# A change to a kernel

A Trainium2 kernel in Tile. Each change is traced through the code before it is run; then its result is given, and at the end why.

## The inputs

From the reference program:

~~~python
D_MODEL = 1024
BATCH = 1
SEQ = 1024
DEPTH = 1
DEC_BATCH = 1
DEC_SEQ = 2048
PAST_LEN = 128
GRID_W = 64
NA_HEADS = 8
NA_HEAD_DIM = 64
NA_WIDTH = NA_HEADS * NA_HEAD_DIM
WIN_R = 8
WIN_C = 16
Q_BLOCK_C = 16
K_BLOCK_C = 32
DN_HEADS = 4
DN_HEAD_DIM = 128
DN_WIDTH = DN_HEADS * DN_HEAD_DIM
CONV_K = 5
CHUNK = 64
N_DIR = 2
EPS = 1e-6
PROJ_SIZES = (3 * NA_WIDTH, NA_WIDTH, 3 * DN_WIDTH, DN_WIDTH, N_DIR * DN_HEADS, N_DIR * DN_HEADS, D_MODEL, D_MODEL)
D_IN = 3 * NA_WIDTH + NA_WIDTH + 3 * DN_WIDTH + DN_WIDTH + 2 * N_DIR * DN_HEADS + 2 * D_MODEL
kernel_name = "hybrid_natten_gdn_encoder"
_drawn_inputs = setup_inputs
def setup_inputs(seed: int = 0) -> dict:
    key = jax.random.key(seed)
    ks = jax.random.split(key, 14)
    nrm = jax.random.normal
    x_prompt = nrm(ks[0], (BATCH, SEQ, D_MODEL), jnp.float32)
    x_sample = nrm(ks[1], (DEC_BATCH, DEC_SEQ, D_MODEL), jnp.float32)
    norm_g = 1.0 + 0.02 * nrm(ks[2], (DEPTH, D_MODEL), jnp.float32)
    w_in = nrm(ks[3], (DEPTH, D_MODEL, D_IN), jnp.float32) * D_MODEL ** -0.5
    attn_q_norm_g = 1.0 + 0.02 * nrm(ks[4], (DEPTH, NA_HEAD_DIM), jnp.float32)
    attn_k_norm_g = 1.0 + 0.02 * nrm(ks[5], (DEPTH, NA_HEAD_DIM), jnp.float32)
    attn_rpb = 0.02 * nrm(ks[6], (DEPTH, NA_HEADS, 2 * WIN_R - 1, 2 * WIN_C - 1), jnp.float32)
    dn_conv_w = nrm(ks[7], (DEPTH, CONV_K, 3 * DN_WIDTH), jnp.float32) * CONV_K ** -0.5
    dn_a_log = jnp.log(jax.random.uniform(ks[8], (DEPTH, N_DIR, DN_HEADS), jnp.float32, minval=1.0, maxval=16.0))
    dt = jnp.exp(jax.random.uniform(ks[9], (DEPTH, N_DIR, DN_HEADS), jnp.float32,
                                    minval=math.log(1e-3), maxval=math.log(1e-1)))
    dn_dt_bias = dt + jnp.log(-jnp.expm1(-dt))
    dn_norm_g = 1.0 + 0.02 * nrm(ks[10], (DEPTH, DN_HEAD_DIM), jnp.float32)
    w_branch_a = nrm(ks[11], (DEPTH, NA_WIDTH, D_MODEL), jnp.float32) * NA_WIDTH ** -0.5
    w_branch_b = nrm(ks[12], (DEPTH, DN_WIDTH, D_MODEL), jnp.float32) * DN_WIDTH ** -0.5
    w_out = nrm(ks[13], (DEPTH, D_MODEL, D_MODEL), jnp.float32) * D_MODEL ** -0.5
    return {"x_prompt": x_prompt, "x_sample": x_sample, "norm_g": norm_g, "w_in": w_in,
            "attn_q_norm_g": attn_q_norm_g, "attn_k_norm_g": attn_k_norm_g, "attn_rpb": attn_rpb,
            "dn_conv_w": dn_conv_w, "dn_a_log": dn_a_log, "dn_dt_bias": dn_dt_bias, "dn_norm_g": dn_norm_g,
            "w_branch_a": w_branch_a, "w_branch_b": w_branch_b, "w_out": w_out}
def setup_inputs(seed=0):
    import zlib
    import numpy as np
    out = dict(_drawn_inputs(seed))
    spreads = {}
    factors = {'norm_g': 5.43,
     'attn_q_norm_g': 8.0,
     'attn_k_norm_g': 8.0,
     'attn_rpb': 112.337,
     'dn_norm_g': 23.926}
    for name, (base, spread) in spreads.items():
        noise = np.random.default_rng([zlib.crc32(name.encode()), seed]).standard_normal(out[name].shape)
        drawn = base * np.exp(spread * noise) if base else spread * noise
        out[name] = __import__('jax').numpy.asarray(drawn.astype(out[name].dtype))
    for name, factor in factors.items():
        out[name] = (out[name] * factor).astype(out[name].dtype)
    return out
~~~

## The kernel

This version passes the check below. Parts that the changes do not touch are left out, as marked.

~~~python
from contextlib import ExitStack
import numpy as np
import concourse.bass as bass
import concourse.tile as tile
from concourse import bass_isa, mybir
F32 = mybir.dt.float32
F16 = mybir.dt.float16
BF16 = mybir.dt.bfloat16
I32 = mybir.dt.int32
AF = mybir.ActivationFunctionType
ALU = mybir.AluOpType
AX = mybir.AxisListType
PSUM = bass.MemoryType.PSUM
DRAM = bass.MemoryType.DRAM
MUL, ADD, SUB, MAX, MIN = ALU.mult, ALU.add, ALU.subtract, ALU.max, ALU.min
D = 1024
EPS = 1e-6
NEG = -1e30
SEQS = (("s", 2048), ("p", 1024))
BLK = 512
NB = 6
QA, KA, VA, ZA, QB, KB, VB, ZB, BA, GA, GB = 0, 512, 1024, 1536, 2048, 2560, 3072, 3584, 4096, 4112, 5136
# ... lines 23 to 32 left out
class K:
    pass
def emit(nc, tc, x_prompt, x_sample, norm_g, w_in, attn_q_norm_g, attn_k_norm_g, attn_rpb, dn_conv_w, dn_a_log,
         dn_dt_bias, dn_norm_g, w_branch_a, w_branch_b, w_out, cst, y_prompt, y_sample, dbg=None, stop=None):
    dbg = dbg or {}
    V, S, G, T, SY = nc.vector, nc.scalar, nc.gpsimd, nc.tensor, nc.sync
    win = w_in[0]
    def pool(name, bufs=1, side=None, space=None):
# ... lines 41 to 43 left out
        if side is not None:
            kw["side"] = side
# ... lines 46 to 49 left out
    p_dr, dr = pool("dr", space=DRAM)
    p_cp, cp = pool("cp")
    ident = cp.tile([128, 128], F32, name="ident")
    SY.dma_start(ident, cst[:, 0:128])
    pg = cp.tile([128, 1], F32, name="pg")
    def pow2(m, p, s, k):
        V.tensor_scalar_max(m, m, 1e-30)
        V.tensor_scalar(p.bitcast(I32), m.bitcast(I32), 0x7F800000, None, op0=ALU.bitwise_and)
        V.tensor_scalar(s.bitcast(I32), p.bitcast(I32), -1.0, float((254 + k) << 23), op0=MUL, op1=ADD)
    def rpow(out, in_, halves, n):
        G.tensor_tensor(out, in_, halves[:, 0:1].to_broadcast([128, n]), op=ALU.pow)
    mhalf = cp.tile([128, 1], F32, name="mhalf")
    G.memset(mhalf, -0.5)
    def wprep(wst_pool, sm, src, hi, lo, tag="xt", bufs=3):
        n = src.shape[1]
        kt = src.shape[0] // 128
        st = wst_pool.tile([128, kt, n], F32, name="wst", tag=tag, bufs=bufs)
        SY.dma_start(st, src.rearrange("(k p) c -> p k c", p=128))
        m = sm.tile([128, 1], F32, name="wm")
        V.tensor_reduce(m, st.rearrange("p k c -> p (k c)"), axis=AX.X, op=MAX, apply_absolute_value=True)
        m2 = sm.tile([128, 1], F32, name="wm2")
        G.partition_all_reduce(m2, m, 128, bass_isa.ReduceOp.max)
        p = sm.tile([128, 1], F32, name="wp_")
        s = sm.tile([128, 1], F32, name="ws_")
        pow2(m2, p, s, 14)
        S.activation(hi, st, AF.Identity, scale=s)
        V.scalar_tensor_tensor(lo, in0=st, scalar=s, in1=hi, op0=MUL, op1=SUB)
        return p
    def gemm(ps, whi, wlo, hh, hl, kt=8, c0=0, c1=128, t0=0, t1=512):
        for k in range(kt):
            T.matmul(ps, whi[:, k, c0:c1], hh[:, k, t0:t1], start=(k == 0), stop=False)
            T.matmul(ps, whi[:, k, c0:c1], hl[:, k, t0:t1], start=False, stop=False)
            T.matmul(ps, wlo[:, k, c0:c1], hh[:, k, t0:t1], start=False, stop=(k == kt - 1))
    hdr = [dr.tile([128, 2, 8 * BLK], F16, name=f"hdr{b}") for b in range(NB)]
    obd = [dr.tile([512, BLK], F32, name=f"obd{b}") for b in range(NB)]
    blk_src = [x_sample[0, BLK * b:BLK * b + BLK, :] for b in range(4)] + \
              [x_prompt[0, BLK * b:BLK * b + BLK, :] for b in range(2)]
    stk = []
    def opn(*a, **k):
        q, t = pool(*a, **k)
# ... lines 90 to 137 stand in the diff
    T.transpose(cw_ps[:, :60], cwr, ident[:60, :60])
    cw = dcp.tile([128, 60], F32, name="cw")
    V.tensor_copy(cw, cw_ps[:, :60])
    dng = dcp.tile([128, 1], F32, name="dng")
    SY.dma_start(dng, dn_norm_g[0].rearrange("(p o) -> p o", o=1))
    nal = dcp.tile([128, 8], F32, name="nal")
    SY.dma_start(nal, dn_a_log.rearrange("o d h -> o (d h)").to_broadcast([128, 8]))
    S.activation(nal, nal, AF.Exp)
    V.tensor_scalar_mul(nal, nal, -1.0)
    dtb = dcp.tile([128, 8], F32, name="dtb")
    SY.dma_start(dtb, dn_dt_bias.rearrange("o d h -> o (d h)").to_broadcast([128, 8]))
    def fscale(p, name):
        f = dcp.tile([128, 1], F32, name=name)
# ... lines 151 to 193 stand in the diff
        V.tensor_scalar_add(z, e, 2.0)
        V.reciprocal(z, z)
        V.tensor_tensor(z, z, e, op=MUL)
        V.tensor_tensor(w, z, z, op=MUL)
        V.tensor_scalar_mul(q, w, 1.0 / 17)
        for n in (15, 13, 11, 9, 7, 5, 3):
            V.scalar_tensor_tensor(q, in0=q, scalar=1.0 / n, in1=w, op0=ADD, op1=MUL)
        V.scalar_tensor_tensor(q, in0=q, scalar=1.0, in1=z, op0=ADD, op1=MUL)
# ... lines 202 to 214 stand in the diff
        S.activation(egc, gc, AF.Exp)
        V.tensor_scalar_mul(negc, egc, -1.0)
        S.activation(egl, gl, AF.Exp)
        V.tensor_tensor(beg, gl, gc, op=SUB)
        S.activation(beg, beg, AF.Exp)
        V.tensor_tensor(beg, beg, beta, op=MUL)
        pr = ps_tr.tile([128, 128], F32, name="pr", tag="tr")
# ... lines 222 to 260 stand in the diff
        S.activation(a2, raw[:, 0:BLK], AF.Identity, scale=cw[:, g:g + 1])
        th = wk.tile([128, 4, 128], F32, name="tap", tag="th")
# ... lines 263 to 320 stand in the diff
        pn = ps_tr.tile([128, 4, 8], F32, name="pn", tag="tr")
        for c in range(4):
            T.matmul(pn[:, c, :], sq[:, c, :], ones, start=True, stop=True)
        r = wk.tile([128, 4], F32, name="rqk", bufs=4)
# ... lines 325 to 331 stand in the diff
            SY.dma_start(row[:, d], src[None, :, :].to_broadcast([128, 4, 128]))
        for d in range(2):
            for c in range(4):
                G.tensor_scalar(DT[:, d, c, :], row[:, d, c, :], tb.gc[:, 4 * bi + c, 4 * d + h:4 * d + h + 1], 0.0,
# ... lines 336 to 341 stand in the diff
                c = 2 * c2 + j
                T.matmul(gq[:, j].rearrange("p a b -> p (a b)"), o.KQ[:, c, 0, :],
                         o.KQ[:, c].rearrange("p a b -> p (a b)"), start=True, stop=True)
            for j in range(2):
                c = 2 * c2 + j
                for d in range(2):
                    V.scalar_tensor_tensor(o.P[:, d, c, :], in0=gq[:, j, 0, :],
                                           scalar=tb.nbeta[:, 4 * bi + c, 4 * d + h:4 * d + h + 1],
# ... lines 350 to 360 stand in the diff
        X = wk.tile([128, 32, 32], F32, name="X", bufs=1)
        YT = wk.tile([128, 1024], F32, name="YT", bufs=1)
        X1 = YT.rearrange("p (a b) -> p a b", a=32)
        for par in range(2):
            SY.dma_start(X[32 * par:32 * par + 32].rearrange("p r k -> p (r k)"),
                         ed[0].rearrange("c b r k -> (c b) (r k)"))
            SY.dma_start(X1[64 + 32 * par:64 + 32 * par + 32].rearrange("p r k -> p (r k)"),
                         ed[1].rearrange("c b r k -> (c b) (r k)"))
        V.tensor_copy(X[64:128], X1[64:128].rearrange("p r k -> p k r"))
        V.memset(X.rearrange("p r k -> p (r k)")[:, 0:1024:33], 1.0)
        yf, tmp = YT[:, 0:512], YT[:, 512:1024]
        Y = yf.rearrange("p (a b) -> p a b", a=16)
# ... lines 373 to 383 stand in the diff
                SY.dma_start(rd[d].rearrange("c b (r2 two) k -> two (c b) r2 k", two=2)[par], Y[p0:p0 + 32])
        RR = wk.tile([128, 2, 512], F32, name="RR", tag="YT", bufs=1)
# ... lines 386 to 391 stand in the diff
                Pd = (Rt, Rc)[d][:, d, 4 * bi:4 * bi + 4, :]
                Qd = (Rc, Rt)[d][:, d, 4 * bi:4 * bi + 4, :]
                E = o.P[:, d]
                sl = lambda b: slice(32 * b, 32 * b + 32)
                for b in range(4):
# ... lines 397 to 403 stand in the diff
                for (a, b) in pairs:
                    S.activation(Z[sl(b)], lv[sl(b), 0], AF.Copy)
                for (a, b) in pairs:
                    for c in range(4):
                        mm32(lv[sl(a), 1, c, :], Z[sl(b), c, :], Pd[sl(b), c, :], b, a)
                qa, qb = pairs[0] if d == 0 else pairs[1]
                for c in range(4):
# ... lines 411 to 416 stand in the diff
                Q6 = Q64[bi]
                V.tensor_copy(Q6[sl(qa), :, ca:ca + 32], Qd[sl(qa)])
# ... lines 419 to 487 stand in the diff
        G.tensor_scalar(a, a, 1.0 / 128, EPS, op0=MUL, op1=ADD)
# ... lines 489 to 570 stand in the diff
        for b in range(NB):
            SY.dma_start(dbg["obn"][b], obd[b])
    if stop == "D":
        close(p_cp)
        close(p_dr)
        return
    oad = [dr.tile([512, BLK], F32, name=f"oad{b}") for b in range(NB)]
    szd = [dr.tile([512, BLK], F32, name=f"szd{b}") for b in range(NB)]
    hr = opn("hr", side="right")
    nw = opn("nw", bufs=2)
    nk = opn("nk", bufs=1)
    wk = opn("nwk", bufs=2)
    sm = opn("nsm", bufs=4)
    ps_mm = opn("n_mm", bufs=2, space=PSUM)
    ps_S = opn("n_S", bufs=2, space=PSUM)
    ps_T = opn("n_T", bufs=2, space=PSUM)
    ps_O = opn("n_O", bufs=2, space=PSUM)
    H = []
    for b in range(NB):
        hh = hr.tile([128, 8, BLK], F16, name=f"rh{b}")
        hl = hr.tile([128, 8, BLK], F16, name=f"rl{b}")
        SY.dma_start(hh.rearrange("p k t -> p (k t)"), hdr[b][:, 0])
        SY.dma_start(hl.rearrange("p k t -> p (k t)"), hdr[b][:, 1])
        H.append((hh, hl))
    gq2, gk2 = sm.tile([128, 1], F32, name="gq2"), sm.tile([128, 1], F32, name="gk2")
# ... lines 596 to 599 left out
    V.scalar_tensor_tensor(gg, in0=gq2, scalar=0.125, in1=gk2, op0=MUL, op1=MUL)
    ga, gb_ = sm.tile([128, 1], F32, name="ga"), sm.tile([128, 1], F32, name="gb_")
    V.scalar_tensor_tensor(ga, in0=gg, scalar=-1.0, in1=gg, op0=MUL, op1=MAX)
    G.partition_all_reduce(gb_, ga, 128, bass_isa.ReduceOp.max)
    V.tensor_scalar_max(gb_, gb_, 2.0 ** -10)
    pq, iq = nk.tile([128, 1], F32, name="pq"), nk.tile([128, 1], F32, name="iq")
    pow2(gb_, pq, iq, 0)
    V.tensor_tensor(gg, gg, iq, op=MUL)
# ... lines 608 to 612 left out
    ud = dr.tile([48, 120, 32], F32, name="ud")
# ... lines 614 to 617 left out
    for ct, off in enumerate((0, -8, -16)):
        for ci in range(16):
            w0 = (max(ci - 8, 0), ci, min(8 + ci, 16))[ct]
            d0 = w0 + off - ci + 15
            SY.dma_start(ud[16 * ct + ci, :, w0:w0 + 16], rp[:, d0:d0 + 16])
    def bias_tile(h, rt):
# ... lines 624 to 626 left out
        for ri in range(8):
            if rt == 0:
                rs = max(ri - 4, 0)
# ... lines 630 to 635 left out
            src = ud.rearrange("(t i) r k -> i t (r k)", t=3)[:, :, 32 * (15 * h + dr0):32 * (15 * h + dr0 + 8)]
# ... lines 637 to 642 left out
    def z_weights(c, tag):
        hi = nw.tile([128, 8, 128], F16, name="zh")
        lo = nw.tile([128, 8, 128], F16, name="zl")
# ... lines 646 to 653 left out
        S.activation(th, pz, AF.Tanh, scale=hf)
        V.scalar_tensor_tensor(th, in0=th, scalar=1.0, in1=pz, op0=ADD, op1=MUL)
        return th
    row0 = (0, 8, 16, 24, 32, 40)
    for hp_ in range(4):
# ... lines 659 to 670 left out
        V.scalar_tensor_tensor(fo, in0=zw[2], scalar=2.0 ** 20, in1=fs[2], op0=MUL, op1=MUL)
        qh, ql, kh, kl = (nk.tile([128, 3072], F16, name=n) for n in ("qh", "ql", "kh", "kl"))
        vd = dr.tile([48, 64, 256], F16, name=f"vd{hp_}")
        for b in range(NB):
            hh, hl = H[b]
            pq4 = ps_T.tile([128, BLK], F32, name="pq4", tag="T")
            pk4 = ps_T.tile([128, BLK], F32, name="pk4", tag="T")
            for t in range(4):
                ts = slice(128 * t, 128 * t + 128)
                pp = ps_mm.tile([128, 384], F32, name="ppn", tag="mm")
# ... lines 681 to 688 left out
                ss = sm.tile([128, 4], F32, name="ssn")
# ... lines 690 to 711 left out
        for rt, bl in enumerate(((0, 4), (1, 2), (3, 5))):
# ... lines 713 to 716 left out
            for b in bl:
# ... lines 718 to 721 left out
                for cb in range(4):
# ... lines 723 to 725 left out
                    for j in range(nch):
                        src = vd[kr + 4 * j:kr + 4 * j + 4, kc:kc + 32, :]
                        SY.dma_start(vw[:, j, :], src)
                    Os = wk.tile([128, 128], F32, name="Os")
                    for hd in range(2):
# ... lines 731 to 739 left out
                        nm = sm.tile([128, 1], F32, name="nm")
# ... lines 741 to 758 left out
                        rs = sm.tile([128, 1], F32, name="rsn")
# ... lines 760 to 763 left out
                ot = wk.tile([128, BLK], F32, name="otn")
# ... lines 765 to 784 left out
    TB = 256
    pw = opn("pw")
    wk = opn("pwk", bufs=2)
    sm = opn("psm", bufs=4)
# ... lines 789 to 791 left out
    def absmax(srcs, name):
        m = sm.tile([128, len(srcs)], F32, name="am")
        for i, src in enumerate(srcs):
# ... lines 795 to 799 left out
        V.tensor_reduce(m1, m, axis=AX.X, op=MAX)
        m2 = sm.tile([128, 1], F32, name="am2")
# ... lines 802 to 809 left out
        S.activation(hi, st, AF.Identity, scale=s)
        V.scalar_tensor_tensor(lo, in0=st, scalar=s, in1=hi, op0=MUL, op1=SUB)
# ... lines 812 to 833 left out
    V.tensor_tensor(fab, pab, po_, op=MUL)
    V.tensor_scalar_mul(fab, fab, 2.0 ** (-1 + 26 - 42))
    srcs = [(x_sample[0], y_sample[0], TB * i) for i in range(8)] + [(x_prompt[0], y_prompt[0], TB * i) for i in range(4)]
    for i, (xs, ys, t0) in enumerate(srcs):
        b, o0 = i // 2, TB * (i % 2)
        cs = slice(o0, o0 + TB)
        hh = wk.tile([128, 8, TB], F16, name="phh")
        hl = wk.tile([128, 8, TB], F16, name="phl")
# ... lines 842 to 844 left out
        ob = wk.tile([128, 4, TB], F32, name="ob", bufs=1)
# ... lines 846 to 848 left out
        G.tensor_tensor(ob, ob, sz, op=MUL)
# ... lines 850 to 854 left out
        m2 = sm.tile([128, 1], F32, name="om2")
        G.partition_all_reduce(m2, m1, 128, bass_isa.ReduceOp.max)
        pp, sp_ = sm.tile([128, 1], F32, name="opp"), sm.tile([128, 1], F32, name="osp")
        pow2(m2, pp, sp_, 14)
        fo = sm.tile([128, 1], F32, name="ofo")
        V.tensor_tensor(fo, pp, fab, op=MUL)
# ... lines 861 to 867 left out
        mh = wk.tile([128, 8, TB], F16, name="mh")
        ml = wk.tile([128, 8, TB], F16, name="ml")
# ... lines 870 to 917 left out
~~~

## The check

Each version is built for the chip and then run in the instruction-level simulator with its race detector on. The run must end, and the outputs must be finite and agree with the reference within bounds. A version can fail by a data race, a semaphore race, a deadlock, NaN or inf, wrong values, a read of memory that it has not written, or a refusal by the build. The simulator fills memory that was never written with NaN and refuses most reads of bytes that still belong to an earlier tile. Tile gives a tile its slot at its first write; tiles of one tag take their slots in the order in which the code first writes them, while other ready work may be reordered; a deadlock over slots is found when the kernel is built.

## Change 1, to the kernel above

~~~diff
--- before.py
+++ after.py
@@ -90,48 +90,44 @@
         stk.append(q)
         return t
     dcp = opn("dcp")
-    wdp = opn("wdp", bufs=3)
+    wdp = opn("wdp", bufs=4)
     slot = opn("slot", bufs=6)
     wk = opn("wk", bufs=2)
     sm = opn("sm", bufs=4)
     ps_mm = opn("ps_mm", bufs=2, space=PSUM)
-    ps_tr = opn("ps_tr", bufs=1, space=PSUM)
+    ps_tr = opn("ps_tr", bufs=2, space=PSUM)
     ps_lv = opn("ps_lv", bufs=1, space=PSUM)
-    ps_sc = opn("ps_sc", bufs=4, space=PSUM)
+    ps_sc = opn("ps_sc", bufs=3, space=PSUM)
     hp = opn("hp", bufs=2, side="right")
     mask = dcp.tile([128, 2, 128], F32, name="mask")
     SY.dma_start(mask.rearrange("p a b -> p (a b)"), cst[:, 128:384])
     ones = dcp.tile([128, 8], F32, name="ones")
     G.memset(ones, 1.0)
     gs = dcp.tile([128, 1], F32, name="gs")
-    def gain(first):
-        grow = wk.tile([128, D], F32, name="grow", tag="xt", bufs=3)
-        SY.dma_start(grow, norm_g.to_broadcast([128, D]))
-        if first:
-            gm = sm.tile([128, 1], F32, name="gm")
-            V.tensor_reduce(gm, grow, axis=AX.X, op=MAX, apply_absolute_value=True)
-            pow2(gm, pg, gs, 0)
-        G.tensor_scalar(grow, grow, gs, 512.0, op0=MUL, op1=MUL)
-        return grow
-    def hprep_rows(src, n, hh, hl, t0, grow):
-        xt = wk.tile([128, D], F32, name="xt", tag="xt", bufs=3)
-        SY.dma_start(xt[:n], src)
+    grow = dcp.tile([128, D], F32, name="grow")
+    SY.dma_start(grow, norm_g.to_broadcast([128, D]))
+    gm = sm.tile([128, 1], F32, name="gm")
+    V.tensor_reduce(gm, grow, axis=AX.X, op=MAX, apply_absolute_value=True)
+    pow2(gm, pg, gs, 0)
+    V.tensor_scalar(grow, grow, gs, 512.0, op0=MUL, op1=MUL)
+    def hprep_rows(src, hh, hl, t0):
+        xt = wk.tile([128, D], F32, name="xt", tag="xt")
+        SY.dma_start(xt, src)
         jk = wk.tile([128, D], BF16, name="jk", tag="th")
         ss = sm.tile([128, 1], F32, name="ss")
-        S.activation(jk[:n], xt[:n], AF.Square, accum_out=ss[:n])
+        S.activation(jk, xt, AF.Square, accum_out=ss)
         rs = sm.tile([128, 1], F32, name="rs")
-        G.tensor_scalar(ss[:n], ss[:n], 1.0 / D, EPS, op0=MUL, op1=ADD)
-        G.tensor_tensor(rs[:n], ss[:n], mhalf[:n], op=ALU.pow)
-        G.tensor_scalar(xt[:n], xt[:n], rs[:n], 1.0, op0=MUL, op1=MUL)
-        G.tensor_tensor(xt[:n], xt[:n], grow[:n], op=MUL)
+        G.tensor_scalar(ss, ss, 1.0 / D, EPS, op0=MUL, op1=ADD)
+        G.tensor_tensor(rs, ss, mhalf, op=ALU.pow)
+        V.scalar_tensor_tensor(xt, in0=xt, scalar=rs, in1=grow, op0=MUL, op1=MUL)
         for half in range(2):
-            pt = ps_tr.tile([128, 4, 128], F32, name="pt", tag="tr")
+            pt = ps_mm.tile([128, 4, 128], F32, name="pt", tag="mm")
             for j in range(4):
                 k = 4 * half + j
-                T.transpose(pt[:, j, :n], xt[:n, 128 * k:128 * k + 128], ident[:n, :n])
-            S.activation(hh[:, 4 * half:4 * half + 4, t0:t0 + n], pt[:, :, :n], AF.Copy)
-            V.tensor_tensor(hl[:, 4 * half:4 * half + 4, t0:t0 + n], pt[:, :, :n],
-                            hh[:, 4 * half:4 * half + 4, t0:t0 + n], op=SUB)
+                T.transpose(pt[:, j, :], xt[:, 128 * k:128 * k + 128], ident)
+            S.activation(hh[:, 4 * half:4 * half + 4, t0:t0 + 128], pt, AF.Copy)
+            V.tensor_tensor(hl[:, 4 * half:4 * half + 4, t0:t0 + 128], pt,
+                            hh[:, 4 * half:4 * half + 4, t0:t0 + 128], op=SUB)
     cwr = wk.tile([60, 128], F32, name="cwr", tag="gr", bufs=1)
     SY.dma_start(cwr, dn_conv_w[0].rearrange("t (g p) -> (t g) p", p=128))
     cw_ps = ps_tr.tile([128, 512], F32, name="cw_ps", tag="tr")
@@ -151,43 +147,41 @@
         V.tensor_scalar(f, p, pg, 2.0 ** -23, op0=MUL, op1=MUL)
         return f
     wba = [dcp.tile([128, 8, 16], F16, name=f"wba{i}") for i in range(2)]
-    pba = wprep(wk, sm, win[:, BA:BA + 16], wba[0], wba[1], tag="wba", bufs=1)
-    fba = dcp.tile([128, 1], F32, name="fba")
+    fba = fscale(wprep(wk, sm, win[:, BA:BA + 16], wba[0], wba[1], tag="gr", bufs=1), "fba")
     wd, fd = {}, {}
     Q64 = [dcp.tile([128, 4, 64], F32, name=f"Q64{i}") for i in range(2)]
     for q6 in Q64:
         G.memset(q6, 0.0)
-    halo = dcp.tile([128, 12, 2], F32, name="halo")
-    SS = [[None, None] for _ in range(4)]
-    def load_w(u, h, pi):
+    def load_w(h, pi):
         w = wdp.tile([128, 2, 8, 128], F16, name="wd")
-        if u["name"] == "s0":
-            c = (QB, KB, VB)[pi] + 128 * h
-            fd[h, pi] = fscale(wprep(wk, sm, win[:, c:c + 128], w[:, 0], w[:, 1]), f"fd{h}{pi}")
-            wd[h, pi] = dr.tile([128, 2048], F16, name=f"wdd{h}{pi}")
-            SY.dma_start(wd[h, pi], w.rearrange("p a k c -> p (a k c)"))
-        else:
-            SY.dma_start(w.rearrange("p a k c -> p (a k c)"), wd[h, pi])
-        return w[:, 0], w[:, 1]
-    units = [dict(name="s0", blks=(0, 1), first=True, last=False),
-             dict(name="s1", blks=(2, 3), first=False, last=True),
-             dict(name="p", blks=(4, 5), first=True, last=True)]
-    def tables(u, hb):
-        pb = ps_mm.tile([128, 8, 16], F32, name="pb", tag="mm")
-        for c in range(8):
-            hh, hl = hb[c // 4]
-            gemm_tok(pb[:, c, :], wba, hh, hl, 128 * (c % 4))
-        ba = wk.tile([128, 8, 16], F32, name="ba", bufs=1)
-        S.activation(ba, pb, AF.Identity, scale=fba)
+        c = (QB, KB, VB)[pi] + 128 * h
+        fd[h, pi] = fscale(wprep(wk, sm, win[:, c:c + 128], w[:, 0], w[:, 1], tag="xt", bufs=2), f"fd{h}{pi}")
+        wd[h, pi] = w[:, 0], w[:, 1]
+    def gemm_tok(ps, w, hh, hl, t0):
+        for k in range(8):
+            T.matmul(ps, hh[:, k, t0:t0 + 128], w[0][:, k, :], start=(k == 0), stop=False)
+            T.matmul(ps, hh[:, k, t0:t0 + 128], w[1][:, k, :], start=False, stop=False)
+            T.matmul(ps, hl[:, k, t0:t0 + 128], w[0][:, k, :], start=False, stop=(k == 7))
+    ba = dcp.tile([128, 8, 16], F32, name="ba")
+    tabs = []
+    def raw_tables(b, hb):
+        pb = ps_mm.tile([128, 4, 16], F32, name="pb", tag="mm")
+        for c in range(4):
+            gemm_tok(pb[:, c, :], wba, *hb, 128 * c)
+        S.activation(ba[:, 4 * (b % 2):4 * (b % 2) + 4, :], pb, AF.Identity, scale=fba)
+    def tables(u):
         be, al = ba[:, :, 0:8], ba[:, :, 8:16]
-        def tl(name, bufs=2):
+        def tl(name, bufs=3):
             return wk.tile([128, 8, 8], F32, name=name, bufs=bufs)
         t = K()
         beta, nbeta = tl("beta"), tl("nbeta")
         S.activation(beta, be, AF.Tanh, scale=0.5)
         V.tensor_scalar(beta, beta, 0.5, 0.5, op0=MUL, op1=ADD)
         V.tensor_scalar_mul(nbeta, beta, -1.0)
-        xa, e, z, w, q = tl("xa", 1), tl("e", 1), tl("z", 1), tl("w", 1), tl("q_", 1)
+        tmp = wk.tile([128, 8, 128], F32, name="tmp", tag="xt")
+        tri = tmp[:, 0:3]
+        SY.dma_start(tri.rearrange("p a b -> p (a b)"), cst[:, 384:768])
+        xa, e, z, w, q, gl = (tmp[:, 3 + i // 2].rearrange("p (i a b) -> p i a b", i=2, a=8)[:, i % 2] for i in range(6))
         V.tensor_tensor(xa, al, dtb[:, None, :].to_broadcast([128, 8, 8]), op=ADD)
         V.scalar_tensor_tensor(e, in0=xa, scalar=-1.0, in1=xa, op0=MUL, op1=MAX)
         S.activation(e, e, AF.Exp, scale=-1.0)
@@ -202,13 +196,11 @@
         V.tensor_scalar(q, q, 2.0, 0.0, op0=MUL, op1=ADD)
         V.scalar_tensor_tensor(q, in0=xa, scalar=0.0, in1=q, op0=MAX, op1=ADD)
         V.tensor_tensor(q, q, nal[:, None, :].to_broadcast([128, 8, 8]), op=MUL)
-        tri = wk.tile([128, 3, 128], F32, name="tri", tag="xt", bufs=3)
-        SY.dma_start(tri.rearrange("p a b -> p (a b)"), cst[:, 384:768])
         pc = ps_tr.tile([128, 2, 8, 8], F32, name="pc", tag="tr")
         T.matmul(pc[:, 0, :, 0:4], tri[:, 0, :], q[:, :, 0:4], start=True, stop=True)
         T.matmul(pc[:, 0, :, 4:8], tri[:, 1, :], q[:, :, 4:8], start=True, stop=True)
         T.matmul(pc[:, 1, :, :], tri[:, 2, :], q, start=True, stop=True)
-        gc, gl = tl("gc"), tl("gl", 1)
+        gc = tl("gc")
         V.tensor_copy(gc, pc[:, 0])
         V.tensor_copy(gl, pc[:, 1])
         egc, negc, egl, beg = tl("egc"), tl("negc"), tl("egl"), tl("beg")
@@ -222,39 +214,28 @@
         T.transpose(pr[:64, :], gc.rearrange("p a b -> p (a b)"), ident)
         gr = wk.tile([64, 128], F32, name="gr", tag="gr", bufs=1)
         V.tensor_copy(gr, pr[:64, :])
-        gd = dr.tile([8, 8, 128], F32, name=f"gd{u['name']}")
+        gd = dr.tile([8, 8, 128], F32, name=f"gd{u}")
         SY.dma_start(gd.rearrange("c e t -> (c e) t"), gr)
         t.beta, t.nbeta, t.gc, t.egc, t.negc, t.egl, t.beg, t.gd = beta, nbeta, gc, egc, negc, egl, beg, gd
-        return t
-    def gemm_tok(ps, w, hh, hl, t0):
-        for k in range(8):
-            T.matmul(ps, hh[:, k, t0:t0 + 128], w[0][:, k, :], start=(k == 0), stop=False)
-            T.matmul(ps, hh[:, k, t0:t0 + 128], w[1][:, k, :], start=False, stop=False)
-            T.matmul(ps, hl[:, k, t0:t0 + 128], w[0][:, k, :], start=False, stop=(k == 7))
-    def project(u, h, pi, hb, mini):
-        g = pi * 4 + h
-        hi, lo = load_w(u, h, pi)
-        rr = []
-        for bi in range(2):
-            r = wk.tile([128, BLK + 4], F32, name="raw", bufs=4)
+        tabs.append(t)
+    FIRST, LAST = (0, 4), (3, 5)
+    raws = {}
+    def project(h, b, hb):
+        for pi in (1, 0, 2):
+            r = wk.tile([128, BLK + 4], F32, name=f"raw{pi}")
             pp = ps_mm.tile([128, BLK], F32, name="pp", tag="mm")
-            gemm(pp, hi, lo, *hb[bi])
+            gemm(pp, *wd[h, pi], *hb)
             S.activation(r[:, 2:BLK + 2], pp, AF.Identity, scale=fd[h, pi])
-            rr.append(r)
-        G.tensor_copy(rr[0][:, BLK + 2:BLK + 4], rr[1][:, 2:4])
-        G.tensor_copy(rr[1][:, 0:2], rr[0][:, BLK:BLK + 2])
-        if u["first"]:
-            G.memset(rr[0][:, 0:2], 0.0)
-        else:
-            G.tensor_copy(rr[0][:, 0:2], halo[:, g, :])
-        if u["last"]:
-            G.memset(rr[1][:, BLK + 2:BLK + 4], 0.0)
-        else:
-            G.tensor_copy(halo[:, g, :], rr[1][:, BLK:BLK + 2])
-            pp = ps_mm.tile([128, 2], F32, name="ppm", tag="mm")
-            gemm(pp, hi, lo, mini[0], mini[1], t1=2)
-            S.activation(rr[1][:, BLK + 2:BLK + 4], pp, AF.Identity, scale=fd[h, pi])
-        return rr
+            if b in FIRST:
+                G.memset(r[:, 0:2], 0.0)
+            else:
+                o = raws[h, b - 1, pi]
+                G.tensor_copy(o[:, BLK + 2:BLK + 4], r[:, 2:4])
+                G.tensor_copy(r[:, 0:2], o[:, BLK:BLK + 2])
+            if b in LAST:
+                G.memset(r[:, BLK + 2:BLK + 4], 0.0)
+            raws[h, b, pi] = r
+            yield
     def conv_silu(raw, g, dst):
         acc = wk.tile([128, 4, 128], F32, name="acc")
         a2 = acc.rearrange("p c t -> p (c t)")
@@ -263,58 +244,56 @@
         t2 = th.rearrange("p c t -> p (c t)")
         S.activation(t2, raw[:, 1:1 + BLK], AF.Identity, scale=cw[:, 12 + g:13 + g])
         G.tensor_tensor(a2, a2, t2, op=ADD)
+        yield
         for t in range(2, 5):
             V.scalar_tensor_tensor(a2, in0=raw[:, t:t + BLK], scalar=cw[:, 12 * t + g:12 * t + g + 1], in1=a2,
                                    op0=MUL, op1=ADD)
+            yield
         th = wk.tile([128, 4, 128], F32, name="th", tag="th")
         S.activation(th, acc, AF.Tanh, scale=0.5)
         if dst is None:
             dst = acc
         V.scalar_tensor_tensor(dst, in0=th, scalar=1.0, in1=acc, op0=ADD, op1=MUL)
+        yield
         return dst
-    def operands(u, h, hb, mini, tb):
-        ob = []
-        for bi in range(2):
-            o = K()
-            o.KQ = slot.tile([128, 4, 2, 128], F32, name="KQ")
-            o.kh = slot.tile([128, 4, 128], F32, name="kh")
-            o.V = slot.tile([128, 4, 128], F32, name="Vt")
-            o.P = slot.tile([128, 2, 4, 128], F32, name="P")
-            o.IT = slot.tile([128, 2, 4, 128], F32, name="IT")
-            o.tb, o.bi, o.h, o.u = tb, bi, h, u
-            ob.append(o)
-        raw = project(u, h, 1, hb, mini)
-        for bi, o in enumerate(ob):
-            sk = conv_silu(raw[bi], 4 + h, None)
-            rk, _ = norms(sk)
-            pt = ps_tr.tile([128, 4, 128], F32, name="ptk", tag="tr")
-            for c in range(4):
-                T.transpose(pt[:, c, :], sk[:, c, :], ident)
-            for c in range(4):
-                if c % 2:
-                    S.activation(o.kh[:, c, :], pt[:, c, :], AF.Identity, scale=rk[:, c:c + 1])
-                else:
-                    V.tensor_scalar_mul(o.kh[:, c, :], pt[:, c, :], rk[:, c:c + 1])
-            pt = ps_tr.tile([128, 4, 128], F32, name="ptk2", tag="tr")
-            for c in range(4):
-                T.transpose(pt[:, c, :], o.kh[:, c, :], ident)
-            S.activation(o.KQ[:, :, 0, :], pt, AF.Copy)
-        raw = project(u, h, 0, hb, mini)
-        for bi, o in enumerate(ob):
-            qv = o.KQ[:, :, 1, :]
-            conv_silu(raw[bi], h, qv)
-            rq, _ = norms(qv)
-            o.rq = slot.tile([128, 4], F32, name="rq", bufs=24)
-            G.tensor_scalar(o.rq, rq, 128.0 ** -0.5, 1.0, op0=MUL, op1=MUL)
-            decays(u, h, bi, o, tb)
-        raw = project(u, h, 2, hb, mini)
-        for bi, o in enumerate(ob):
-            sv = conv_silu(raw[bi], 8 + h, None)
-            pt = ps_tr.tile([128, 4, 128], F32, name="ptv", tag="tr")
-            for c in range(4):
-                T.transpose(pt[:, c, :], sv[:, c, :], ident)
-            S.activation(o.V, pt, AF.Copy, scale=0.5)
-        return ob
+    def operands(h, b):
+        o = K()
+        o.KQ = slot.tile([128, 4, 2, 128], F32, name="KQ")
+        o.kh = slot.tile([128, 4, 128], F32, name="kh")
+        o.V = slot.tile([128, 4, 128], F32, name="Vt")
+        o.P = slot.tile([128, 2, 4, 128], F32, name="P")
+        o.IT = slot.tile([128, 2, 4, 128], F32, name="IT")
+        o.tb, o.bi, o.h, o.b = tabs[b // 2], b % 2, h, b
+        obs[h, b] = o
+        sk = yield from conv_silu(raws.pop((h, b, 1)) if b in LAST else raws[h, b, 1], 4 + h, None)
+        rk, _ = norms(sk)
+        pt = ps_tr.tile([128, 4, 128], F32, name="ptk", tag="tr")
+        for c in range(4):
+            T.transpose(pt[:, c, :], sk[:, c, :], ident)
+        yield
+        for c in range(4):
+            if c % 2:
+                S.activation(o.kh[:, c, :], pt[:, c, :], AF.Identity, scale=rk[:, c:c + 1])
+            else:
+                V.tensor_scalar_mul(o.kh[:, c, :], pt[:, c, :], rk[:, c:c + 1])
+        pt = ps_tr.tile([128, 4, 128], F32, name="ptk2", tag="tr")
+        for c in range(4):
+            T.transpose(pt[:, c, :], o.kh[:, c, :], ident)
+        S.activation(o.KQ[:, :, 0, :], pt, AF.Copy)
+        yield
+        qv = o.KQ[:, :, 1, :]
+        yield from conv_silu(raws[h, b, 0], h, qv)
+        rq, _ = norms(qv)
+        o.rq = slot.tile([128, 4], F32, name="rq", bufs=24)
+        G.tensor_scalar(o.rq, rq, 128.0 ** -0.5, 1.0, op0=MUL, op1=MUL)
+        yield
+        yield from decays(h, o)
+        sv = yield from conv_silu(raws[h, b, 2], 8 + h, None)
+        pt = ps_tr.tile([128, 4, 128], F32, name="ptv", tag="tr")
+        for c in range(4):
+            T.transpose(pt[:, c, :], sv[:, c, :], ident)
+        S.activation(o.V, pt, AF.Copy, scale=0.5)
+        yield
     def norms(x):
         sq = wk.tile([128, 4, 128], F32, name="sq", tag="th")
         S.activation(sq, x, AF.Square)
@@ -325,7 +304,8 @@
         V.tensor_scalar_add(r, pn[:, :, 0], 4 * EPS)
         rpow(r, r, mhalf, 4)
         return r, pn
-    def decays(u, h, bi, o, tb):
+    def decays(h, o):
+        tb, bi = o.tb, o.bi
         row = DT = o.IT
         for d in range(2):
             src = tb.gd[4 * bi:4 * bi + 4, 4 * d + h, :]
@@ -336,6 +316,7 @@
                                 op0=SUB, op1=MIN)
         G.tensor_tensor(DT, DT, mask[:, :, None, :].to_broadcast([128, 2, 4, 128]), op=ADD)
         S.activation(DT, DT, AF.Exp)
+        yield
         for c2 in range(2):
             gq = ps_tr.tile([128, 2, 2, 128], F32, name="gq", tag="tr")
             for j in range(2):
@@ -350,11 +331,12 @@
                                            in1=DT[:, d, c, :], op0=MUL, op1=MUL)
                 V.tensor_tensor(o.IT[:, :, c, :], gq[:, j, None, 1, :].to_broadcast([128, 2, 128]),
                                 DT[:, :, c, :], op=MUL)
-    def inverse(u, h, ob):
-        ed = dr.tile([2, 8, 4, 32, 32], F32, name=f"ed{u['name']}{h}")
-        rd = dr.tile([2, 8, 4, 32, 32], F32, name=f"rd{u['name']}{h}")
-        for d in range(2):
-            for bi in range(2):
+            yield
+    def inverse(nm, ob):
+        ed = dr.tile([2, 8, 4, 32, 32], F32, name=f"ed{nm}")
+        rd = dr.tile([2, 8, 4, 32, 32], F32, name=f"rd{nm}")
+        for bi in range(2):
+            for d in range(2):
                 for b in range(4):
                     SY.dma_start(ed[d, 4 * bi:4 * bi + 4, b].rearrange("c r k -> r c k"),
                                  ob[bi].P[32 * b:32 * b + 32, d, :, 32 * b:32 * b + 32])
@@ -373,11 +355,13 @@
         G.memset(yf, 0.0)
         for q in range(4):
             G.memset(yf[32 * q:32 * q + 32, (q % 2):512:34], 1.0)
+        yield
         for i in range(30, -1, -1):
             c0, m, n = i // 2, 32 - i, 16 - i // 2
             tv = tmp[:, 0:n * m].rearrange("p (a b) -> p a b", a=n)
             V.tensor_tensor(tv, Y[:, c0:, i:], X[:, i, None, i:].to_broadcast([128, n, m]), op=MUL)
             V.tensor_reduce(Y[:, c0:, i], tv, axis=AX.X, op=ADD)
+            yield
         for d in range(2):
             for par in range(2):
                 p0 = 64 * d + 32 * par
@@ -386,6 +370,7 @@
         Rc, Rt = (RR[:, q].rearrange("p (d c k) -> p d c k", d=2, c=8) for q in range(2))
         SY.dma_start(Rc, rd.rearrange("d c b r k -> (b r) (d c) k").rearrange("p (d c) k -> p d c k", d=2))
         V.transpose(RR[:, 1], RR[:, 0])
+        yield
         for bi in range(2):
             o = ob[bi]
             for d in range(2):
@@ -397,7 +382,7 @@
                     (S.activation if b % 2 else G_copy)(E[sl(b), :, sl(b)], Pd[sl(b)], *((AF.Copy,) if b % 2 else ()))
                 pairs = ((0, 1), (2, 3)) if d == 0 else ((1, 0), (3, 2))
                 lv = ps_lv.tile([128, 4, 4, 32], F32, name="lv", tag="lv")
-                Z = wk.tile([128, 4, 32], F32, name="Z")
+                Z = wk.tile([128, 4, 32], F32, name="Z", bufs=1)
                 for (a, b) in pairs:
                     for c in range(4):
                         mm32(lv[sl(b), 0, c, :], E[sl(a), c, sl(b)], Qd[sl(a), c, :], a, b)
@@ -411,6 +396,7 @@
                     mm32(lv[sl(qb), 2, c, :], Pd[sl(qb), c, :], Z[sl(qb), c, :], qb, qb)
                 for (a, b) in pairs:
                     S.activation(E[sl(a), :, sl(b)], lv[sl(a), 1], AF.Copy)
+                yield
                 A = 0 if d == 0 else 64
                 B = 64 - A
                 ca, cb = 32 * qa - A, 32 * qb - A
@@ -419,69 +405,75 @@
                 S.activation(Q6[sl(qb), :, cb:cb + 32], Qd[sl(qb)], AF.Copy)
                 V.tensor_copy(Q6[sl(qb), :, ca:ca + 32], lv[sl(qb), 2])
                 lv = ps_lv.tile([128, 2, 4, 64], F32, name="lv2", tag="lv")
-                Z2 = wk.tile([128, 4, 64], F32, name="Z2")
+                Z2 = wk.tile([128, 4, 64], F32, name="Z2", bufs=1)
                 for c in range(4):
                     T.matmul(lv[B:B + 64, 0, c, :], E[A:A + 64, c, B:B + 64], Q6[A:A + 64, c, :], start=True, stop=True)
                 V.tensor_copy(Z2[B:B + 64], lv[B:B + 64, 0])
                 for c in range(4):
                     T.matmul(lv[A:A + 64, 1, c, :], Z2[B:B + 64, c, :], E[B:B + 64, c, B:B + 64], start=True, stop=True)
                 S.activation(E[A:A + 64, :, B:B + 64], lv[A:A + 64, 1], AF.Copy)
+                yield
     def G_copy(out, in_):
         V.tensor_copy(out, in_)
     def mm32(out, lhsT, rhs, r, c):
         T.matmul(out, lhsT, rhs, start=True, stop=True, tile_position=(32 * r, 32 * c))
-    def step(o, d, c, first_chunk, first_visit, P, IT):
+    SS = {}
+    def step(o, d, c, first_chunk, first_visit):
         h, tb, c8 = o.h, o.tb, 4 * o.bi + c
+        key = (o.b >= 4, d)
         e = 4 * d + h
         col = lambda t: t[:, c8, e:e + 1]
-        S0 = SS[h][d]
-        pk = ps_sc.tile([128, 3, 128], F32, name="pk", tag="sc")
-        M = o.M[:, c, :]
+        P, IT = o.P[:, d], o.IT[:, d]
+        if first_visit:
+            o.d0 = d
+        M = o.P[:, o.d0, c, :]
+        pk = ps_sc.tile([128, 4, 128], F32, name="pk", tag="sc")
         if not first_chunk:
+            S0 = SS[key]
             T.matmul(pk[:, 0], o.KQ[:, c, 0, :], S0, start=True, stop=True)
             T.matmul(pk[:, 1], o.KQ[:, c, 1, :], S0, start=True, stop=True)
-            t = wk.tile([128, 128], F32, name="t")
+            t = wk.tile([128, 128], F32, name="t", bufs=3)
             V.scalar_tensor_tensor(t, in0=pk[:, 0], scalar=col(tb.negc), in1=o.V[:, c, :], op0=MUL, op1=ADD)
+        else:
+            t = o.V[:, c, :]
+        yield
+        T.matmul(pk[:, 0], P[:, c, :], t, start=True, stop=True)
+        vn2 = wk.tile([128, 128], F32, name="vn2", bufs=3)
+        S.activation(vn2, pk[:, 0], AF.Identity, scale=col(tb.beg))
+        vn = wk.tile([128, 128], F32, name="vn", bufs=3)
+        S.activation(vn, pk[:, 0], AF.Identity, scale=col(tb.beta))
+        if not first_chunk:
             if first_visit:
                 S.activation(M, pk[:, 1], AF.Identity, scale=col(tb.egc))
             else:
-                m2 = wk.tile([128, 128], F32, name="m2", tag="m2")
+                m2 = wk.tile([128, 128], F32, name="m2", tag="m2", bufs=3)
                 S.activation(m2, pk[:, 1], AF.Identity, scale=col(tb.egc))
                 G.tensor_tensor(M, M, m2, op=ADD)
+        yield
+        T.matmul(pk[:, 2], o.kh[:, c, :], vn2, start=True, stop=True)
+        T.matmul(pk[:, 3], IT[:, c, :], vn, start=True, stop=True)
+        if first_chunk:
+            SS[key] = wk.tile([128, 128], F32, name=f"S{int(key[0])}{d}", bufs=1)
+            V.tensor_copy(SS[key], pk[:, 2])
         else:
-            t = o.V[:, c, :]
-        yield
-        py = ps_sc.tile([128, 2, 128], F32, name="py", tag="sc")
-        T.matmul(py[:, 0], P[:, c, :], t, start=True, stop=True)
-        vn2 = wk.tile([128, 128], F32, name="vn2")
-        S.activation(vn2, py[:, 0], AF.Identity, scale=col(tb.beg))
-        vn = wk.tile([128, 128], F32, name="vn")
-        S.activation(vn, py[:, 0], AF.Identity, scale=col(tb.beta))
-        yield
-        T.matmul(pk[:, 2], o.kh[:, c, :], vn2, start=True, stop=True)
-        if first_chunk:
-            S1 = S0 if S0 is not None else wk.tile([128, 128], F32, name=f"S{h}{d}", bufs=1)
-            V.tensor_copy(S1, pk[:, 2])
+            V.scalar_tensor_tensor(S0, in0=S0, scalar=col(tb.egl), in1=pk[:, 2], op0=MUL, op1=ADD)
+        if first_chunk and first_visit:
+            S.activation(M, pk[:, 3], AF.Copy)
         else:
-            S1 = S0
-            V.scalar_tensor_tensor(S1, in0=S0, scalar=col(tb.egl), in1=pk[:, 2], op0=MUL, op1=ADD)
-        T.matmul(py[:, 1], IT[:, c, :], vn, start=True, stop=True)
-        if first_chunk and first_visit:
-            S.activation(M, py[:, 1], AF.Copy)
-        else:
-            V.tensor_tensor(M, M, py[:, 1], op=ADD)
-        SS[h][d] = S1
-    def run(*gens):
+            V.tensor_tensor(M, M, pk[:, 3], op=ADD)
+    def side(*gens):
         gens = list(gens)
         while gens:
             for g in list(gens):
                 if next(g, g) is g:
                     gens.remove(g)
+            yield
     def finish(o):
-        pt = ps_lv.tile([128, 4, 128], F32, name="ptf", tag="lv")
+        M = o.P[:, o.d0]
+        pt = ps_sc.tile([128, 4, 128], F32, name="ptf", tag="sc")
         ss = wk.tile([128, 4], F32, name="ssf")
         for c in range(4):
-            S.activation(pt[:, c, :], o.M[:, c, :], AF.Square, accum_out=ss[:, c:c + 1])
+            S.activation(pt[:, c, :], M[:, c, :], AF.Square, accum_out=ss[:, c:c + 1])
         a = wk.tile([128, 4], F32, name="af")
         G.tensor_tensor(a, ss, o.rq, op=MUL)
         G.tensor_tensor(a, a, o.rq, op=MUL)
@@ -489,82 +481,78 @@
         rpow(a, a, mhalf, 4)
         G.tensor_tensor(a, a, o.rq, op=MUL)
         for c in range(4):
-            G.tensor_scalar(o.M[:, c, :], o.M[:, c, :], a[:, c:c + 1], 1.0, op0=MUL, op1=MUL)
-            T.transpose(pt[:, c, :], o.M[:, c, :], ident)
-        ot = o.M.rearrange("p c t -> p (c t)")
+            G.tensor_scalar(M[:, c, :], M[:, c, :], a[:, c:c + 1], 1.0, op0=MUL, op1=MUL)
+            T.transpose(pt[:, c, :], M[:, c, :], ident)
+        ot = M.rearrange("p c t -> p (c t)")
         S.activation(ot, pt.rearrange("p c t -> p (c t)"), AF.Identity, scale=dng)
-        b = o.u["blks"][o.bi]
-        SY.dma_start(obd[b][128 * o.h:128 * o.h + 128, :], ot)
-    kept = {}
-    for u in units:
-        hb = []
-        grow = gain(u["name"] == "s0")
-        for b in u["blks"]:
-            hh = hp.tile([128, 8, BLK], F16, name="hh")
-            hl = hp.tile([128, 8, BLK], F16, name="hl")
-            for j in range(4):
-                hprep_rows(blk_src[b][128 * j:128 * j + 128, :], 128, hh, hl, 128 * j, grow)
-            SY.dma_start(hdr[b][:, 0], hh.rearrange("p k t -> p (k t)"))
-            SY.dma_start(hdr[b][:, 1], hl.rearrange("p k t -> p (k t)"))
-            hb.append((hh, hl))
-        mini = None
-        if not u["last"]:
-            mini = (wk.tile([128, 8, 2], F16, name="mh", bufs=1), wk.tile([128, 8, 2], F16, name="ml", bufs=1))
-            hprep_rows(blk_src[u["blks"][1] + 1][0:2, :], 2, mini[0], mini[1], 0, grow)
-        if u["name"] == "s0":
-            V.tensor_scalar(fba, pba, pg, 2.0 ** -23, op0=MUL, op1=MUL)
-        tb = tables(u, hb)
+        SY.dma_start(obd[o.b][128 * o.h:128 * o.h + 128, :], ot)
+    obs = {}
+    def scans(h, it):
+        ob = [obs[h, 2 * it], obs[h, 2 * it + 1]]
+        yield from inverse(f"{h}{it}", ob)
+        for n in range(8):
+            bi, c = divmod(n, 4)
+            gens = [step(ob[bi], 0, c, it != 1 and n == 0, it == 0 or n <= 3)]
+            if it:
+                bi, c = divmod(7 - n, 4)
+                gens.append(step(ob[bi], 1, c, n == 0, n <= 3))
+            yield from side(*gens)
+        if it:
+            for o in ob:
+                finish(o)
+                yield
+        if it == 1:
+            for b in (1, 0):
+                o = obs[h, b]
+                for c in range(3, -1, -1):
+                    yield from side(step(o, 1, c, False, False))
+                finish(o)
+                yield
+    def feed():
+        prev = None
         for h in range(4):
-            ob = operands(u, h, hb, mini, tb)
-            inverse(u, h, ob)
-            for o in ob:
-                o.M = slot.tile([128, 4, 128], F32, name="M", bufs=3)
-            seq = [(0, bi, c) for bi in range(2) for c in range(4)]
-            both = u["last"]
-            nf = 8
-            for n in range(nf):
-                bi, c = divmod(n, 4)
-                o = ob[bi]
-                fv = True if not both else n <= 3
-                gens = [step(o, 0, c, u["first"] and n == 0, fv, o.P[:, 0], o.IT[:, 0])]
-                if both:
-                    r = 7 - n
-                    bi, c = divmod(r, 4)
-                    o = ob[bi]
-                    gens.append(step(o, 1, c, n == 0, n <= 3, o.P[:, 1], o.IT[:, 1]))
-                run(*gens)
-            if both:
-                for o in ob:
-                    finish(o)
-            else:
-                for o in ob:
-                    sp = dr.tile([128, 14 * 256], F32, name=f"sp{h}{o.bi}")
-                    SY.dma_start(sp[:, 0:1024], o.KQ.rearrange("p a b c -> p (a b c)"))
-                    SY.dma_start(sp[:, 1024:1536], o.kh.rearrange("p a b -> p (a b)"))
-                    SY.dma_start(sp[:, 1536:2048], o.V.rearrange("p a b -> p (a b)"))
-                    SY.dma_start(sp[:, 2048:2560], o.P[:, 1].rearrange("p a b -> p (a b)"))
-                    SY.dma_start(sp[:, 2560:3072], o.IT[:, 1].rearrange("p a b -> p (a b)"))
-                    SY.dma_start(sp[:, 3072:3584], o.M.rearrange("p a b -> p (a b)"))
-                    kept[h, o.bi] = (o, sp)
-        if u["name"] == "s1":
-            for bi in (1, 0):
-                for h in range(4):
-                    o, sp = kept[h, bi]
-                    o.KQ = slot.tile([128, 4, 2, 128], F32, name="KQ")
-                    o.kh = slot.tile([128, 4, 128], F32, name="kh")
-                    o.V = slot.tile([128, 4, 128], F32, name="Vt")
-                    o.P = slot.tile([128, 2, 4, 128], F32, name="P")
-                    o.IT = slot.tile([128, 2, 4, 128], F32, name="IT")
-                    o.M = slot.tile([128, 4, 128], F32, name="M", bufs=3)
-                    SY.dma_start(o.KQ.rearrange("p a b c -> p (a b c)"), sp[:, 0:1024])
-                    SY.dma_start(o.kh.rearrange("p a b -> p (a b)"), sp[:, 1024:1536])
-                    SY.dma_start(o.V.rearrange("p a b -> p (a b)"), sp[:, 1536:2048])
-                    SY.dma_start(o.P[:, 0].rearrange("p a b -> p (a b)"), sp[:, 2048:2560])
-                    SY.dma_start(o.IT[:, 0].rearrange("p a b -> p (a b)"), sp[:, 2560:3072])
-                    SY.dma_start(o.M.rearrange("p a b -> p (a b)"), sp[:, 3072:3584])
-                    for c in range(3, -1, -1):
-                        run(step(o, 1, c, False, False, o.P[:, 0], o.IT[:, 0]))
-                    finish(o)
+            if h == 0:
+                for pi in (1, 0, 2):
+                    load_w(0, pi)
+            for b in range(NB):
+                hh = hp.tile([128, 8, BLK], F16, name="hh")
+                hl = hp.tile([128, 8, BLK], F16, name="hl")
+                if h == 0:
+                    for j in range(4):
+                        hprep_rows(blk_src[b][128 * j:128 * j + 128, :], hh, hl, 128 * j)
+                        yield
+                    SY.dma_start(hdr[b][:, 0], hh.rearrange("p k t -> p (k t)"))
+                    SY.dma_start(hdr[b][:, 1], hl.rearrange("p k t -> p (k t)"))
+                    raw_tables(b, (hh, hl))
+                else:
+                    SY.dma_start(hh.rearrange("p k t -> p (k t)"), hdr[b][:, 0])
+                    SY.dma_start(hl.rearrange("p k t -> p (k t)"), hdr[b][:, 1])
+                yield from project(h, b, (hh, hl))
+                if h == 0 and b % 2:
+                    tables(b // 2)
+                if h < 3 and b >= 3:
+                    load_w(h + 1, (1, 0, 2)[b - 3])
+                if prev:
+                    yield from operands(*prev)
+                    if prev[1] % 2:
+                        yield prev[0], prev[1] // 2
+                prev = h, b
+        yield from operands(*prev)
+        yield 3, 2
+    back, credit = [], 0.0
+    rate = 1.5
+    for r in feed():
+        if r is not None:
+            back.append(scans(*r))
+        credit += rate
+        while credit >= 1 and back:
+            credit -= 1
+            if next(back[0], 1) == 1:
+                back.pop(0)
+        credit = min(credit, 1.0)
+    for g in back:
+        for _ in g:
+            pass
     while stk:
         close(stk.pop())
     if "obn" in dbg:
~~~

### Trace

1. The hunks in order.
- Pools: `wdp` goes 3→4, `ps_tr` 1→2, `ps_sc` 4→3. `grow` moves into `dcp`, and tag `xt` goes from 3 slots to 2. `hprep_rows` handles only 128 rows and puts `pt` on tag `mm`.
- Weights: `load_w` keeps its weights in `wdp`. `wba` staging uses tag `gr`. `halo`, `mini` and the DRAM weight copies go.
- Tables: `ba` is persistent, `raw_tables` is called per block, and the temporaries lie in a `tmp` tile of tag `xt`.
- `project`, `conv_silu`, `operands`, `decays` and `inverse` become generators. The raw tiles become `raw0..raw2`.
- Scan: `pk` grows to four quarters, `py` goes, M lives in `o.P[:, o.d0]`, and the states are `S00,S01,S10,S11`.
- Driver: `feed` and `scans` are interleaved by `credit`. The DRAM spill `sp` goes.

2. PSUM. The banks are mm 2 + tr 2 + lv 1 + sc 3 = 8. `pk` [128,4,128] F32 is 2048 B, exactly one bank. The scan pair holds two `pk` tiles across yields, and `finish` takes one `sc` tile afterwards. Three slots suffice.

3. SBUF bytes, taking 32 B as the smallest tile.
- `slot`: 6·16384 + 768 = 99072. `wdp`: 16384. `hp`: 4·8192 = 32768.
- `wk`: xt 8192, th 4096, gr 512, raw 6·2080 = 12480, acc 4096, tables 21·256 = 5376, X and YT 8192, Z and Z2 1536, t/vn/vn2/m2 6144, S 2048, small 256. The sum is 52928.
- `dcp` is about 9024, `sm` 896, `cp` 576.
- The total is 211648, against 208 KiB = 212992 by the Trainium skill's SBUF page.
- Changes against the old version: wdp +4096, xt −4096, grow +4096, raw +4160, tables +256, scan temporaries +2048, Z −1536, S −2048, M −6144, wba −512, halo and mini −160. The net is +160, so the old total was 211488. Left-out lines may hold small tiles; 1344 B remain by this count.

4. Who fills the raw columns? `project(h,b)` writes 2..513. For b=0 and 4, columns 0..1 are cleared. For b=1, `o[:, BLK+2:BLK+4]` of block 0 and `r[:, 0:2]` are copied. For b=3 and 5 the tail is cleared. `operands(*prev)` follows `project` of the next block, so block 0 is read with its tail filled. Block 5 has its tail cleared already. All 516 columns are written before the conv.

5. Raw slots: two per name. `project(h,2)` needs block 0's slot. Its last readers are the copies in `project(h,1)` and the conv in `operands(h,0)`, both earlier in the code. Across heads, `project(1,0)` needs raw(0,4), read by `operands(0,4)` in the b=5 trip. This holds too.

6. Tables. `raw_tables` for b=0 and 1 fills both halves of `ba`, then `tables(0)` reads it before b=2 overwrites it. `operands(0,0)` runs in trip b=1 after `tables(0)`, so `tabs[0]` exists; `operands(0,4)` runs after `tables(2)`. In `tmp`, `tri` takes rows 0..2. The six temporaries take rows 3..5 as halves of 64 floats, viewed [8,8], with no overlap. The persistent tables have 3 slots for 3 units. `pg` is written before `fscale` reads it.

7. Can the weights lock up? `wd[0,1]`, `wd[0,0]`, `wd[0,2]` take three slots and `load_w(1,1)` at b=3 takes the fourth. `load_w(1,0)` at b=4 needs a fifth, and all four are still needed: three by `project(0,5)`, one by the next head. Its `wst` is already in one of two `xt` slots and stays. At b=5 the four `xt` row tiles pass one at a time through the other slot, each ending at its transposes. `project(0,5)` with pi=1 then runs and frees `wd[0,1]`. It needs raw1(3)'s slot, released by `operands(0,3)`, which touches neither `wdp` nor `xt`. So `load_w(1,0)` resumes, and `load_w(1,2)` takes `wd[0,0]`'s slot after the pi=0 gemm. No cycle.

8. Can the operand slots lock up? Six slots hold (0,0)..(0,5). `operands(1,0)` writes `kh` as the seventh, which needs the last reads of (0,2) or (0,3) in `scans(0,1)`, possibly later in the code. The scans take tags sc, lv, X, YT, Z, Z2, t, vn, vn2, m2, S.., ssf, af. The feed takes xt, th, acc, raw, tr, mm, gr, rqk, the table tiles, and the tags of `dcp`, `wdp`, `hp`, `sm` and `slot`. The sets are disjoint, and `scans(0,1)` needs only operands through (0,3) and the earlier scan. The blocked write therefore cannot stop what frees it. (0,0) and (0,1) free at the end of the same scan, serving (1,2) and (1,3). `rq` has 24 slots for 24 tiles.

9. M over P. On it=0, n=0, d=0, P[:,0,0] is read by the matmul to `pk[:, 0]`, and M is written afterwards from `pk[:, 3]`. Direction 1 later reads P[:,1]. On it=1, block 2 gets d0=0 and block 3 gets d0=1 at n=0. At n=4, d=0 works on block 3 with P[:,0], while M is P[:,1,0], consumed at n=3. Block 2 mirrors this. The reverse pass over blocks 1 and 0 keeps d0=0 and reads P[:,1]. No matrix is lost before use.

10. `pk` quarters. `pk[:, 0]` is rewritten after `t` has read it, which Tile orders within the bank. Does `start=True` destroy `pk[:, 1]`, read later? The Trainium skill's PSUM page says only the bits are cleared, not the data. Every matmul here is a lone start/stop, so nothing accumulates on cleared bits.

11. States. `first_chunk` for d=0 is n=0 of it=0 and 2; for d=1 it is n=0 of it=1 and 2. The key separates sample from prompt. It=1 reuses S00 from it=0, and S01 continues into blocks 1 and 0. The next head's S00 comes only after the earlier scan, since only `back[0]` advances. The single slot per name suffices.

12. Generators. `next(back[0], 1) == 1` meets only None from live scans. `feed` yields tuples only for finished odd blocks; the last head ends with `yield 3, 2`, and the tail loop drains `back`. All 12 units run and all 24 `obd` pieces are written. `hdr` is written in head 0 and read from head 1 through tracked DRAM tiles.

13. New operand forms: `V.scalar_tensor_tensor(xt, ..., scalar=rs, in1=grow)` is all SBUF from partition 0; the V scaling of `grow` uses a pointer and an immediate. GpSimd touches no PSUM tile. Scaling is unchanged up to rounding.

14. Weighing. The riskiest new access is the `wdp` write in `load_w(1,0)` while its staging holds an `xt` slot; it closes on `gemm(pp, *wd[h, pi], *hb)` in `project(0,5)`, reachable through the remaining `xt` slot. Next comes the thin SBUF margin, with only 160 B of growth. No fault was found; the forecast is a pass.

Verdict before the run: it passes the check (chance of passing: 86 in 100).

### Result

The version passed the check.

## Why change 1 passed

A near version was refused by the build:

~~~text
ValueError: Not enough space for pool "hp" with 32 kb per partition, max_allocated=0 in MemoryType.SB. There was 25.65625 kb per partition left
  Pool allocated at kernel.py:47
  line 902, in kernel: emit(nc, tc, **aps)
  line 886, in emit: close(p_cp)
  line 49, in close: p.__exit__(None, None, None)
~~~

From that version to this one:

~~~diff
--- before.py
+++ after.py
@@ -163,5 +163,5 @@
             T.matmul(ps, hh[:, k, t0:t0 + 128], w[1][:, k, :], start=False, stop=False)
             T.matmul(ps, hl[:, k, t0:t0 + 128], w[0][:, k, :], start=False, stop=(k == 7))
-    bas = [dcp.tile([128, 8, 16], F32, name=f"ba{u}") for u in range(3)]
+    ba = dcp.tile([128, 8, 16], F32, name="ba")
     tabs = []
     def raw_tables(b, hb):
@@ -169,7 +169,7 @@
         for c in range(4):
             gemm_tok(pb[:, c, :], wba, *hb, 128 * c)
-        S.activation(bas[b // 2][:, 4 * (b % 2):4 * (b % 2) + 4, :], pb, AF.Identity, scale=fba)
+        S.activation(ba[:, 4 * (b % 2):4 * (b % 2) + 4, :], pb, AF.Identity, scale=fba)
     def tables(u):
-        be, al = bas[u][:, :, 0:8], bas[u][:, :, 8:16]
+        be, al = ba[:, :, 0:8], ba[:, :, 8:16]
         def tl(name, bufs=3):
             return wk.tile([128, 8, 8], F32, name=name, bufs=bufs)
@@ -179,5 +179,8 @@
         V.tensor_scalar(beta, beta, 0.5, 0.5, op0=MUL, op1=ADD)
         V.tensor_scalar_mul(nbeta, beta, -1.0)
-        xa, e, z, w, q = tl("xa", 1), tl("e", 1), tl("z", 1), tl("w", 1), tl("q_", 1)
+        tmp = wk.tile([128, 8, 128], F32, name="tmp", tag="xt")
+        tri = tmp[:, 0:3]
+        SY.dma_start(tri.rearrange("p a b -> p (a b)"), cst[:, 384:768])
+        xa, e, z, w, q, gl = (tmp[:, 3 + i // 2].rearrange("p (i a b) -> p i a b", i=2, a=8)[:, i % 2] for i in range(6))
         V.tensor_tensor(xa, al, dtb[:, None, :].to_broadcast([128, 8, 8]), op=ADD)
         V.scalar_tensor_tensor(e, in0=xa, scalar=-1.0, in1=xa, op0=MUL, op1=MAX)
@@ -198,5 +201,5 @@
         T.matmul(pc[:, 0, :, 4:8], tri[:, 1, :], q[:, :, 4:8], start=True, stop=True)
         T.matmul(pc[:, 1, :, :], tri[:, 2, :], q, start=True, stop=True)
-        gc, gl = tl("gc"), tl("gl", 1)
+        gc = tl("gc")
         V.tensor_copy(gc, pc[:, 0])
         V.tensor_copy(gl, pc[:, 1])
@@ -216,6 +219,4 @@
         t.beta, t.nbeta, t.gc, t.egc, t.negc, t.egl, t.beg, t.gd = beta, nbeta, gc, egc, negc, egl, beg, gd
         tabs.append(t)
-    tri = dcp.tile([128, 3, 128], F32, name="tri")
-    SY.dma_start(tri.rearrange("p a b -> p (a b)"), cst[:, 384:768])
     FIRST, LAST = (0, 4), (3, 5)
     raws = {}
@@ -382,5 +383,5 @@
                 pairs = ((0, 1), (2, 3)) if d == 0 else ((1, 0), (3, 2))
                 lv = ps_lv.tile([128, 4, 4, 32], F32, name="lv", tag="lv")
-                Z = wk.tile([128, 4, 32], F32, name="Z")
+                Z = wk.tile([128, 4, 32], F32, name="Z", bufs=1)
                 for (a, b) in pairs:
                     for c in range(4):
@@ -405,5 +406,5 @@
                 V.tensor_copy(Q6[sl(qb), :, ca:ca + 32], lv[sl(qb), 2])
                 lv = ps_lv.tile([128, 2, 4, 64], F32, name="lv2", tag="lv")
-                Z2 = wk.tile([128, 4, 64], F32, name="Z2")
+                Z2 = wk.tile([128, 4, 64], F32, name="Z2", bufs=1)
                 for c in range(4):
                     T.matmul(lv[B:B + 64, 0, c, :], E[A:A + 64, c, B:B + 64], Q6[A:A + 64, c, :], start=True, stop=True)
@@ -453,5 +454,5 @@
         T.matmul(pk[:, 3], IT[:, c, :], vn, start=True, stop=True)
         if first_chunk:
-            SS[key] = wk.tile([128, 128], F32, name=f"S{int(key[0])}{d}")
+            SS[key] = wk.tile([128, 128], F32, name=f"S{int(key[0])}{d}", bufs=1)
             V.tensor_copy(SS[key], pk[:, 2])
         else:
~~~

The tightest place is SBUF space. In the near version the pool `hp` asked for 32 KiB per partition and the message says 25.65625 KiB were left: 6496 B short.

The differing lines return 7680 B per partition:
- one `ba` in place of three `bas`: 1024
- `xa, e, z, w, q, gl` moved into `tmp`: 6·256 = 1536
- `tri` moved out of `dcp` into the same `tmp`: 1536
- `bufs=1` on `Z`: 512
- `bufs=1` on `Z2`: 1024
- `bufs=1` on the four `S` tiles: 2048

That leaves 1184 B. The rule, from the message, is that all open pools must fit together in a partition.

The savings stay correct. `tables(b // 2)` reads `ba` before the next pair's `raw_tables` rewrites it. `tmp` has rows 0 to 2 for `tri` and halves of rows 3 to 5 for the six temporaries. Only `back[0]` advances, so a state such as `S00` has one owner. `it == 1` continues the sample state `S00` and creates `S01` at its first chunk; each state is created once per head, after the last reads of the previous head's, so one slot per name is enough.

The build accepted the sum and the simulator found the values right. A chip run is not run.

The trace in hindsight. The forecast was right. Step 3 decided it: it added the pools in bytes to 211648 and found a margin of 1344 B under 208 KiB. The near version's message, less 7680 B, gives 1184 B, so 160 B lie outside that count. What holds them is not shown; the step had allowed for some bytes it could not see. Its +160 B against the old kernel recounts correctly. Steps 6 and 11 closed the shared `ba`, the `tmp` views and the single state slots. The pass settles the open doubts of steps 7 and 8 about slot lock-up, since the build found no cycle.

To carry over. When a rewrite keeps tiles resident and lengthens buffers, add every pool per partition in bytes against the usable SBUF. For each buffer cut to one slot or folded into a shared tile, check that its last reader comes before the next writer.
